# A change to a kernel

A Trainium2 kernel in Tile. Each change is traced through the code before it is run; then its result is given, and at the end why.

## The inputs

From the reference program:

~~~python
D_MODEL = 2048
BATCH = 1
SEQ = 512
DEPTH = 1
HEAD_DIM = 64
A_HEADS = 8
A_WIDTH = A_HEADS * HEAD_DIM
DILATED_PAIRS = ((128, 1), (512, 4), (2048, 16))
B_WIDTH = 512
CONV_WIDTH = 31
C_Q_HEADS = 16
C_KV_HEADS = 2
C_WIDTH = C_Q_HEADS * HEAD_DIM
C_WINDOW = 128
MIX_WIDTH = A_WIDTH + B_WIDTH + C_WIDTH
IN_WIDTHS = (A_WIDTH, A_WIDTH, A_WIDTH,
             B_WIDTH, B_WIDTH,
             C_WIDTH, C_KV_HEADS * HEAD_DIM, C_KV_HEADS * HEAD_DIM)
IN_WIDTH = sum(IN_WIDTHS)
D_FF = -(-(8 * D_MODEL) // (3 * 256)) * 256
BLOCK = 128
EPS = 1e-6
kernel_name = "hybrid_dilated_conformer_swa_sink_block"
_drawn_inputs = setup_inputs
def setup_inputs(seed: int = 0) -> dict:
    key = jax.random.key(seed)
    ks = jax.random.split(key, 17)
    f32 = jnp.float32
    nrm = lambda k, shp: jax.random.normal(k, shp, dtype=f32)
    return {
        "x": nrm(ks[0], (BATCH, SEQ, D_MODEL)),
        "norm1_g": 1.0 + 0.02 * nrm(ks[1], (DEPTH, D_MODEL)),
        "w_in": nrm(ks[2], (DEPTH, D_MODEL, IN_WIDTH)) * D_MODEL ** -0.5,
        "a_q_g": 1.0 + 0.02 * nrm(ks[3], (DEPTH, HEAD_DIM)),
        "a_k_g": 1.0 + 0.02 * nrm(ks[4], (DEPTH, HEAD_DIM)),
        "conv_w": nrm(ks[5], (DEPTH, CONV_WIDTH, B_WIDTH)) * CONV_WIDTH ** -0.5,
        "conv_b": 0.02 * nrm(ks[6], (DEPTH, B_WIDTH)),
        "conv_ln_g": 1.0 + 0.02 * nrm(ks[7], (DEPTH, B_WIDTH)),
        "conv_ln_b": 0.02 * nrm(ks[8], (DEPTH, B_WIDTH)),
        "c_q_g": 1.0 + 0.02 * nrm(ks[9], (DEPTH, HEAD_DIM)),
        "c_k_g": 1.0 + 0.02 * nrm(ks[10], (DEPTH, HEAD_DIM)),
        "c_sinks": 0.5 * nrm(ks[11], (DEPTH, C_Q_HEADS)),
        "w_out": nrm(ks[12], (DEPTH, MIX_WIDTH, D_MODEL)) * MIX_WIDTH ** -0.5,
        "norm2_g": 1.0 + 0.02 * nrm(ks[13], (DEPTH, D_MODEL)),
        "w_gate": nrm(ks[14], (DEPTH, D_MODEL, D_FF)) * D_MODEL ** -0.5,
        "w_up": nrm(ks[15], (DEPTH, D_MODEL, D_FF)) * D_MODEL ** -0.5,
        "w_down": nrm(ks[16], (DEPTH, D_FF, D_MODEL)) * D_FF ** -0.5,
    }
def setup_inputs(seed=0):
    import zlib
    import numpy as np
    out = dict(_drawn_inputs(seed))
    spreads = {}
    factors = {'norm1_g': 6.191,
     'a_q_g': 8.0,
     'a_k_g': 8.0,
     'conv_b': 17.287,
     'conv_ln_g': 35.366,
     'conv_ln_b': 36.42,
     'c_q_g': 8.0,
     'c_k_g': 8.0,
     'c_sinks': 200.0,
     'norm2_g': 12.438}
    for name, (base, spread) in spreads.items():
        noise = np.random.default_rng([zlib.crc32(name.encode()), seed]).standard_normal(out[name].shape)
        drawn = base * np.exp(spread * noise) if base else spread * noise
        out[name] = __import__('jax').numpy.asarray(drawn.astype(out[name].dtype))
    for name, factor in factors.items():
        out[name] = (out[name] * factor).astype(out[name].dtype)
    return out
~~~

## The kernel

This version passes the check below. Parts that the changes do not touch are left out, as marked.

~~~python
from collections import defaultdict
from contextlib import ExitStack
import concourse.bass as bass
import concourse.tile as tile
from concourse import mybir
from concourse._compat import with_exitstack
from concourse.masks import make_identity
F32 = mybir.dt.float32
F32R = mybir.dt.float32r
I32 = mybir.dt.int32
AF = mybir.ActivationFunctionType
ALU = mybir.AluOpType
P = 128
T = 512
NT = T // P
D = 2048
KT = D // P
HD = 64
HALF = (slice(0, HD), slice(HD, 2 * HD))
EPS = 1e-6
BIG = -1.0e30
NF = 44
F_CHUNKS = [44]
N_IN = 30
HEAD4 = 4
TAPS = 31
NB = 4
OUT_ORDER = (list(range(16)), [n + o for n in range(6) for o in (0, 8)] + [6, 7, 14, 15])
TAPS_FROM, TAPS_FAST, TAP_TICKS = 19, 47, 1.8
TAPS_2 = 6
V_AHEAD = 2
WARM = 8
PAUSE_FROM, TAP_PAUSE = 205, 9
SQ, KW, VD, TD, EV = 3, 4, 4, 2, 1
C_TICKS = (1, 6, 2, 2, 2, 2, 4, 1, 5)
A_TICKS = (0, 7, 2, 1, 3, 1, 3, 1, 2)
# ... lines 37 to 43 stand in the diff
SUMS_AT = {1: [(-4, -3, 0, 2)], 2: [(-5, -2, 1, 5), (-3, -1, 2, 6)]}
RAW_PLAIN = "22b sb 21 22a 11 sa 12".split()
RAW_BUFS = 7
RAW_EARLY = 5
SPLIT_BUFS = 3
X_AHEAD = 8
SPLIT_AHEAD = 2
ORDER = (5, 1, 7, 6, 2, 4, 3)
TH = T // 2
NJ = KT // 2
# ... lines 54 to 60 stand in the diff
N_DOWN = N_TURNED + 8
RINGS = {"22": ("22a", "x0", "22b"), "s": ("sa", "sb", "x1"), "21": ("21", "x2"), "1": ("11", "12", "x3")}
LAID = (5, 7, 6, 4, 3, 1, 2)
C_G1, C_G2, C_CW, C_CB, C_LG, C_LB, C_QK, C_SINK, C_ALL = 0, 16, 32, 156, 160, 164, 168, 172, 188
class Ticks:
    def __init__(self):
        self.now = 0
        self.due = defaultdict(list)
    def after(self, n, fn, *args):
        self.due[self.now + n].append((fn, args))
    def tick(self):
        for fn, args in self.due.pop(self.now, []):
            fn(*args)
        self.now += 1
    def drain(self):
        while self.due:
            self.tick()
class Heads(dict):
    def __init__(self, shared):
        super().__init__()
        self.shared = shared
    def __missing__(self, key):
        return self.shared[key]
@with_exitstack
def kernel_body(ctx: ExitStack, tc: tile.TileContext, xT, wi, wo, wgu, wd, cst_in, outT):
    nc = tc.nc
    cp = ctx.enter_context(tc.tile_pool(name="consts", bufs=1))
    wp = ctx.enter_context(tc.tile_pool(name="weights", bufs=1))
    sp = ctx.enter_context(tc.tile_pool(name="slots", bufs=N_SLOTS))
    xp = ctx.enter_context(tc.tile_pool(name="wide", bufs=1))
    ctx.enter_context(tc.manual_schedule())
    psum = {}
    def open_banks(**pools):
        if "stack" in psum:
            psum.pop("stack").close()
        psum["stack"] = ctx.enter_context(ExitStack())
        for name, bufs in pools.items():
            psum[name] = psum["stack"].enter_context(
                tc.tile_pool(name=f"{name}{len(pools)}", bufs=bufs, space=bass.MemoryType.PSUM))
    psum["tiles"] = ctx.enter_context(tc.tile_pool(name="tiles", bufs=COLUMN_BANKS, space=bass.MemoryType.PSUM))
    open_banks(banks=8 - COLUMN_BANKS)
    ticks = Ticks()
    def slot(name, dt=F32, cols=T):
        return sp.tile([P, cols], dt, name=name, tag="s")
    def wide(i, name, dt=F32):
        return xp.tile([P, 2 * T], dt, name=name, tag=f"x{i}")
    def bank(name, cols=T):
        return psum["banks"].tile([P, cols], F32, name=name, tag="b")
    def column(name):
        return psum["tiles"].tile([P, T], F32, name=name, tag="c")
    units = [wi[0][:, :T], wi[0][:, T:]] + [wi[u] for u in range(1, 2 * N_IN)]
    units += [wo[2 * n + half] for half in range(2) for n in OUT_ORDER[half]]
    entries, works = [], []
    sums = defaultdict(list)
    raws, held = {}, {}
    def take(buf, key, n=1024):
        assert buf not in held
        held[buf] = key
        if buf[0] == "x":
            raws[key] = (wide(int(buf[1]), f"w{key}"), n)
        else:
            raws[key] = (wp.tile([P, 1024], F32, name=f"w{key}", tag=f"raw{buf}", bufs=1), n)
        return raws[key][0]
    def drop(key):
        for buf in [b for b, k in held.items() if k == key]:
            held.pop(buf)
        return raws.pop(key)
    for u, unit in enumerate(units):
        entries.append((RAW_PLAIN[u % RAW_BUFS], u, [unit]))
        works.append((u, True, nc.vector))
# ... lines 131 to 134 left out
    def down_group(name, n, subs):
# ... lines 136 to 138 left out
        for ks in (("21", "22"), ("11",), ("12",)):
            for i in range(many):
                for k in ks:
                    entries.append((ring(k if k[0] == "2" else "1"), key[k, i], subs[i][k]))
        for i in range(many):
            into[i] = ring("s")
        def add(i, to, a, b, last=None):
            def go():
                out = raws[key[to, i]][0] if to == a else take(into[i], key[to, i], n)
# ... lines 148 to 152 left out
        for i in range(many):
            at_sum = FIRST_SUMS_AT[i] if name == "w0" else SUMS_AT[many][i]
            for d, args in zip(at_sum, (("s", "21", "22"), ("21", "21", "11"), ("s", "s", "11", "11"),
                                        ("s", "s", "12"))):
                sums[u + d].append(add(i, *args))
        for k, last in (("s", False), ("11", False), ("21", True), ("s", False), ("12", True), ("22", True), ("s", True)):
            works.extend((key[k, i], last, None) for i in range(many))
    def down_block(n, half, first, count, tiles=1):
        return [bass.AP(tensor=wd.tensor, offset=wd.offset + (n * P * NF + half * NP + first) * P,
                        ap=[[NF * P, P], *([[P * NF * P, tiles]] if tiles > 1 else ()), [1, count * P]])]
    def set_of(g):
        return (g + 1) // 2 % 2
# ... lines 165 to 167 left out
    for g in range(G_STEPS):
        down_group(f"w{g}", 8 * P, [{f"{i + 1}{k + 1}": wide_block(g, i, k, J_SET * set_of(g) + 2 * sub)
                                     for i in range(2) for k in range(2)} for sub in range(2)])
    for t in range(N_DOWN):
        if t < N_TURNED:
            subs = [(4 * (t % 2), BY * (t // 2) + i, 2, 4) for i in range(0, BY, 2)]
# ... lines 174 to 179 left out
    at = {"entry": 0, "split": 0, "use": 0}
# ... lines 181 to 221 left out
    def sums_now():
        for fn in sums.pop(at["use"], ()):
            fn()
    def next_unit(ahead=SPLIT_AHEAD, split=split_up_to):
# ... lines 226 to 230 left out
        return splits.pop(u)
# ... lines 232 to 238 left out
    def load_first(k):
        x = slot(f"x{k}")
        nc.sync.dma_start(x, xT[k])
        xs.append(x)
# ... lines 243 to 263 left out
    def stat_rows(out, src, rhs):
        for i in range(NT):
            nc.tensor.matmul(out[:, i], src[:, i * P:(i + 1) * P], rhs, start=True, stop=True)
    def turned_rows(src, name):
        b = bank(name)
        for i in range(NT):
# ... lines 270 to 273 left out
    def spread(src4, name, b=None):
        b = bank(name) if b is None else b
        for i in range(NT):
            nc.tensor.transpose(b[:, i * P:(i + 1) * P], src4[:, i:i + 1].to_broadcast([P, P]), ident)
        return b
    def small(name, cols=NT):
        return cp.tile([P, cols], F32, name=name, tag="small", bufs=24)
# ... lines 281 to 287 left out
    nc.gpsimd.iota(di, pattern=[[-1, T]], base=3 * P, channel_multiplier=1)
    di2 = slot("di2", I32)
    nc.gpsimd.iota(di2, pattern=[[0, NT], [-1, P]], base=0, channel_multiplier=1)
    def masks():
# ... lines 292 to 299 left out
        nc.vector.scalar_tensor_tensor(mult_a, df, 0.0, mult_a, op0=ALU.is_ge, op1=ALU.mult)
        nc.vector.tensor_scalar(bias_a, mult_a, 0.0, BIG, op0=ALU.is_equal, op1=ALU.mult)
        nc.vector.tensor_copy(df, di2)
        nc.vector.tensor_scalar(bias_c, df[:, :P], 0.0, BIG, op0=ALU.is_lt, op1=ALU.mult)
        nc.vector.tensor_scalar(later_keys, df[:, :P], 0.0, None, op0=ALU.is_gt)
        nc.vector.tensor_scalar(earlier, df[:, :2 * P], 0.0, None, op0=ALU.is_lt)
        for i in range(2):
            nc.vector.scalar_tensor_tensor(gqk[:, i:i + 1], col(C_QK + 2 * i), 8.0, col(C_QK + 2 * i + 1),
                                           op0=ALU.mult, op1=ALU.mult)
        nc.vector.tensor_scalar(nsink, cst[:, C_SINK:C_SINK + 16], -1.0, None, op0=ALU.mult)
    h_hi, h_lo = [], []
    for _ in range(WARM):
# ... lines 312 to 314 left out
    def scaled(x, g, tag, k):
        if k < N_WIDE:
            both = wide(k, f"{tag}{k}", F32R)
            hi, lo = both[:, :T], both[:, T:]
        else:
            hi, lo = slot(f"{tag}h{k}", F32R), slot(f"{tag}l{k}", F32R)
        nc.scalar.activation(hi, x, AF.Copy, scale=g)
        nc.vector.scalar_tensor_tensor(lo, x, g, hi.bitcast(F32), op0=ALU.mult, op1=ALU.subtract)
# ... lines 323 to 330 left out
    def token_scale(acc, n, name, b=None):
        if b is None:
            b = turned_rows(acc, name)
        else:
            stat_rows(b[:, :, None], acc, ones)
        v, r = small(name + "v"), small(name + "r")
        nc.vector.tensor_scalar(v, b, 1.0 / n, EPS, op0=ALU.mult, op1=ALU.add)
        nc.gpsimd.tensor_tensor(r, v, nhalf[:, :NT], op=ALU.pow)
        return v, r
# ... lines 340 to 346 left out
    for k in range(KT):
# ... lines 348 to 358 left out
        hi, lo = h_hl.pop(k)
        h_hi.append(hi)
        h_lo.append(lo)
        for i in range(NT):
            s = slice(i * P, (i + 1) * P)
            mm3(g4[i], hi[:, s], lo[:, s], wh[:, o:o + T], wl[:, o:o + T], k == 0, k == KT - 1)
        o += T
    xs = None
    c64 = cp.tile([P, NT], F32, name="c64")
    r1b = slot("r1b")
    v1, r1 = token_scale(ssum, D, "n1")
    nc.vector.tensor_scalar(c64, v1, HD * EPS, None, op0=ALU.mult)
# ... lines 371 to 394 left out
    def tap(j, i):
        w = TAPS - 1 - i
        c = col(C_CW + j * TAPS + w)
        if i == 0:
            yconv[j] = slot(f"y{j}")
            nc.vector.tensor_scalar(yconv[j], hconv[j], c, col(C_CB + j), op0=ALU.mult, op1=ALU.add)
        else:
            nc.vector.scalar_tensor_tensor(yconv[j][:, i:], hconv[j][:, :T - i], c, yconv[j][:, i:],
                                           op0=ALU.mult, op1=ALU.add)
        if i == TAPS - 1:
            hconv.pop(j)
# ... lines 406 to 414 left out
    def ln_mean():
# ... lines 416 to 418 left out
        for n in ("hi", "lo"):
            nc.tensor.matmul(b, part[:, :P], ln.pop(n), start=n == "hi", stop=n == "lo")
    def ln_center():
        b = ln.pop("mu")
# ... lines 423 to 428 left out
    def ln_var():
        ln["r"] = token_scale(ln.pop("s"), 512, "lv")[1]
    def ln_out(mix):
# ... lines 432 to 434 left out
        for j in range(NB):
            nc.scalar.activation(yconv[j], yconv[j], AF.Silu, bias=col(C_LB + j), scale=col(C_LG + j))
# ... lines 437 to 439 left out
    def head_scales(b, name, then):
        raw = slot(name + "raw")
        nc.scalar.copy(raw, b)
        def flip():
            b2 = bank(name + "f")
            for i in range(NT):
# ... lines 446 to 451 left out
        def total(sq):
            v = cp.tile([P, NT, 2], F32, name=name + "v", tag="hsv", bufs=3)
            nc.vector.tensor_reduce(v.rearrange("p a b -> p (a b)"), sq.rearrange("p (a b) -> p a b", b=HD),
                                    axis=mybir.AxisListType.X, op=ALU.add)
            nc.vector.tensor_add(v, v, c64[:, :, None].to_broadcast([P, NT, 2]))
            ticks.after(1, power, v)
        def power(v):
            r = cp.tile([P, NT, 2], F32, name=name + "r", tag="hsr", bufs=4)
# ... lines 460 to 480 left out
    def do_k(box, b, name, gi):
# ... lines 482 to 485 left out
        both = []
        def widen(r):
            wide = slot(name + "wide")
            nc.scalar.copy(wide.rearrange("p (a b c) -> p a b c", a=NT, b=2),
                           r[:, :, :, None].to_broadcast([P, NT, 2, HD]))
            ticks.after(1, flip, wide)
        def flip(wide):
            b2 = bank(name + "t")
            for i in range(NT):
                nc.tensor.transpose(b2[:, i * P:(i + 1) * P], wide[:, i * P:(i + 1) * P], ident)
            ticks.after(1, scale, b2)
        def scale(b2):
            for h in range(2):
                both.append(slot(f"{name}{h}"))
                nc.vector.scalar_tensor_tensor(both[h][HALF[h]], raw[HALF[h]], gqk[HALF[h], gi:gi + 1], b2[HALF[h]],
                                               op0=ALU.mult, op1=ALU.mult)
            ticks.after(1, twin)
        def twin():
            for h in range(2):
                nc.sync.dma_start(both[h][HALF[1 - h]], both[h][HALF[h]])
            ticks.after(TD, high)
        def high():
            box["k"] = [(slot(f"{name}h{h}", F32R), slot(f"{name}l{h}", F32R)) for h in range(2)]
            for h in range(2):
                nc.scalar.copy(box["k"][h][0], both[h])
            ticks.after(1, low)
        def low():
            for h, (hi, lo) in enumerate(box["k"]):
                nc.vector.tensor_sub(lo, both[h], hi.bitcast(F32))
            if gi == 1:
                box["k0"] = [slot(f"{name}0{h}", F32R, 2 * P) for h in range(2)]
                for k0, src in zip(box["k0"], both):
                    nc.scalar.copy(k0[:, :P], src[:, :P])
                    nc.vector.tensor_sub(k0[:, P:], src[:, :P], k0[:, :P].bitcast(F32))
    def load_v(box, j):
        name = f"av{j}"
        t = slot(name + "s")
        nc.sync.dma_start(t.rearrange("p (i c) -> p i c", i=NT),
                          bass.AP(tensor=vd.tensor, offset=vd.offset + j * P, ap=[[T, P], [P * T, NT], [1, P]]))
        src = t.rearrange("p (a b c) -> p a b c", a=NT, b=2)
        def high():
            box["v"] = [slot(f"{name}{h}", F32R).rearrange("p (a b c) -> p a b c", a=NT, b=2) for h in range(2)]
# ... lines 528 to 535 left out
    def do_v(box, b, name):
        vs = slot(name + "s")
        nc.vector.tensor_mul(vs, b, r1b)
        def flip():
            b2 = bank(name + "t")
            for i in range(NT):
                nc.tensor.transpose(b2[:, i * P:(i + 1) * P], vs[:, i * P:(i + 1) * P], ident)
            ticks.after(1, high, b2.rearrange("p (a b c) -> p a b c", a=NT, b=2))
        def high(src):
            box["v"] = [slot(f"{name}{h}", F32R).rearrange("p (a b c) -> p a b c", a=NT, b=2) for h in range(2)]
            full = slot(name + "w").rearrange("p (a b c) -> p a b c", a=NT, b=2)
# ... lines 547 to 550 left out
        def low(src, full):
            for h, v in enumerate(box["v"]):
                nc.vector.tensor_sub(v[:, :, 1 - h], src[:, :, h], v[:, :, h].bitcast(F32))
            step = slot(name + "d").rearrange("p (a b c) -> p a b c", a=NT, b=2)
            nc.vector.tensor_sub(step[:, 1:], full[:, :NT - 1], src[:, 1:])
            ticks.after(1, step_high, step)
        def step_high(step):
            box["dv"] = [slot(f"{name}d{h}", F32R).rearrange("p (a b c) -> p a b c", a=NT, b=2) for h in range(2)]
# ... lines 559 to 572 left out
    class Head:
# ... lines 574 to 580 left out
        def start(self, t0):
            _, _, step, s1, sx, s2, *_ = C_TICKS if self.grouped else A_TICKS
# ... lines 583 to 604 left out
        def top(self, u):
# ... lines 606 to 618 left out
            for i, k0, n, o in reversed(self.us[u]):
                if self.grouped and i:
                    continue
                other = with_kl if self.grouped else bias_a[:, T - n:]
                nc.vector.tensor_tensor_reduce(b[:, o:o + n], b[:, o:o + n], other,
                                               op0=ALU.add, op1=ALU.max, scale=1.0, scalar=-3.0e38,
# ... lines 625 to 627 left out
            if self.grouped:
                s = slice(0, NT)
            nc.vector.scalar_tensor_tensor(nm[:, s], mx[:, s], -1.0, rq[:, s, h], op0=ALU.mult, op1=ALU.mult)
            if self.grouped:
                nc.vector.tensor_scalar(nm, nm, nsink[:, self.number:self.number + 1], None, op0=ALU.min)
        def exps(self, u):
            b, rq, h, s = self.banks.pop(u), self.box["rq"], self.h, self.tiles(u)
            e = self.es[u] = self.es[0] if self.grouped and u else slot(f"{self.name}e{u}")
            for i, k0, n, o in self.us[u]:
                to, src, acc = e[:, o:o + n], b[:, o:o + n], {}
                if self.grouped:
                    to, src = e[:, i * P:(i + 1) * P], b[:, o + n - P:o + n]
                    acc = dict(accum_out=self.den[:, i:i + 1])
                nc.scalar.activation(to, src, AF.Exp, bias=self.nm[:, i:i + 1], scale=rq[:, i, h:h + 1], **acc)
            if self.grouped and u == 1:
                nc.scalar.activation(self.mx, self.nm, AF.Exp, bias=col(C_SINK + self.number))
        def norm(self, u):
            e, den, rd, s = self.es[u], self.den, self.rd, self.tiles(u)
            for i, k0, n, o in self.us[u]:
                nc.vector.scalar_tensor_tensor(e[:, o:o + n], e[:, o:o + n], 1.0, mult_a[:, T - n:],
                                               op0=ALU.mult, op1=ALU.mult, accum_out=den[:, i:i + 1])
            nc.vector.reciprocal(rd[:, s], den[:, s])
            for i, k0, n, o in self.us[u]:
                nc.gpsimd.tensor_scalar(e[:, o:o + n], e[:, o:o + n], rd[:, i:i + 1], None, op0=ALU.mult)
# ... lines 652 to 663 left out
    def attention(box, mi):
# ... lines 665 to 668 left out
        def head(h):
            one = Head("a", box, mi, h, None)
            one.stats(cp.tile([P, 4, NT], F32, name=f"{mi}{h}d", tag="soft", bufs=2))
# ... lines 672 to 722 left out
    def grouped_attention(two):
# ... lines 724 to 727 left out
        def heads(h):
            pair = [Head("c", box, mi, h, numbers[h]) for box, mi, numbers in two]
            name, box = pair[0].name, two[0][0]
            d = cp.tile([P, 4, 2, NT], F32, name=f"{name}d2", tag="softs", bufs=2)
# ... lines 732 to 734 left out
            def norm():
                _, top, den, rd = (d[:, i].rearrange("p k i -> p (k i)") for i in range(4))
                nc.vector.tensor_add(den, den, d[:, 0].rearrange("p k i -> p (k i)"))
                nc.vector.reciprocal(rd, den)
                for k, one in enumerate(pair):
                    own = one.es[0].rearrange("p (i k) -> p i k", k=P)
                    nc.gpsimd.tensor_mul(own, own, one.rd[:, :, None].to_broadcast([P, NT, P]))
# ... lines 742 to 757 left out
            def earlier_part(part, t, p):
                out = before[part, t] = slot(f"{name}b{part}{t}", F32R)
                o = 2 * P if t == 0 else 0
                nc.gpsimd.tensor_mul(out[:, o:].rearrange("p (i k) -> p i k", k=P),
                                     p[:, o:].bitcast(F32).rearrange("p (i k) -> p i k", k=P),
                                     later_keys[:, None].to_broadcast([P, (T - o) // P, P]))
# ... lines 764 to 805 left out
    def split_mix(name):
        if name not in m_hi:
            m = mix.pop(name)
# ... lines 809 to 812 left out
    vd = tc.dram_tile([NT, P, T], F32, name="vd")
    def keep_v(i, b):
        t = slot(f"vt{i}")
        nc.scalar.activation(t, b, AF.Copy, scale=r1[:, i:i + 1])
# ... lines 817 to 834 left out
    boxes, waiting = {}, []
    for name in PROJ[HEAD4:]:
# ... lines 837 to 850 left out
        elif what == "v":
# ... lines 852 to 854 left out
        if what == "q":
            if kind == "a":
                load_v(box, int(j))
                attention(boxes.pop(j), kind + j)
                continue
            waiting.append((box, kind + j, (int(j), int(j) + 8)))
# ... lines 861 to 865 left out
    ssum2 = slot("ssum2")
# ... lines 867 to 872 left out
    ops, opening_ops = {}, {}
    x2d = {n: tc.dram_tile([P, T], F32, name=f"x2d{n}") for n in range(KT)}
    hd = {j: tc.dram_tile([P, 7 * T], F32, name=f"hd{j}") for j in range(NJ)}
    for buf in ("x1", "x3"):
        held[buf] = "ops"
    def halves(t):
        return t[:, :TH], t[:, TH:]
    def operand(q, j, src):
        if q == 5 and j < N_WIDE:
            if j % 2 == 0:
                opening_ops[j] = wide(j + 1, f"h5_{j}", F32R)
            t = ops[q, j] = opening_ops[j - j % 2][:, j % 2 * T:(j % 2 + 1) * T]
        else:
            t = ops[q, j] = slot(f"h{q}_{j}", F32R)
        hi, lo = (by_block(v) for v in halves(t))
# ... lines 888 to 890 left out
        ticks.after(1, nc.sync.dma_start, hd[j][:, LAID.index(q) * T:(LAID.index(q) + 1) * T], t.bitcast(F32))
    def by_block(v):
        return v.rearrange("p (b a c) -> p a b c", b=2, c=32)
    h2, tops = {}, {}
    def residual(n, b, half):
        if half == 0:
            t = x2[n] = xr.pop(n)
# ... lines 898 to 906 left out
    def scale_x2(n):
        t = x2.pop(n)
        h2[n], sq = slot(f"h2_{n}"), slot(f"sr{n}")
        nc.scalar.activation(h2[n], t, AF.Copy, scale=col(C_G2 + n))
        if n < KT - 1:
            nc.scalar.activation(sq if n else ssum2, t, AF.Square)
            ticks.after(1, add_x2, n, sq)
        else:
            nc.vector.tensor_add(ssum2, ssum2, h2.pop("square"))
            ticks.after(1, nc.scalar.activation, sq, t, AF.Square)
            add_x2(n, sq)
    def add_x2(n, sq):
        j = n % NJ
        eng = nc.gpsimd if n < KT - 2 else nc.vector
        if n < NJ:
            tops[j] = slot(f"ta{j}")
            (h11, h12), n1 = halves(h2[j]), tops[j][:, :TH]
            eng.tensor_sub(n1, h11, h12)
            ticks.after(1, operands, j, (1, h11), (5, n1))
        else:
            (h11, h12), (h21, h22) = halves(h2.pop(j)), halves(h2.pop(n))
            ta, tb = tops.pop(j), slot(f"tb{j}")
            n3, (n2, n4) = ta[:, TH:], halves(tb)
            eng.tensor_sub(n3, h12, h22)
            eng.tensor_sub(n2, n3, h11)
            eng.tensor_add(n4, n2, h21)
            if n < KT - 1:
                ticks.after(1, operands, j, (7, n3), (6, n2), (2, h21))
                ticks.after(2, operands, j, (4, n4), (3, h22))
            else:
                ticks.after(0, operands, j, (7, n3), (6, n2))
                ticks.after(1, eng.tensor_add, ssum2, ssum2, sq)
                ticks.after(2, operands, j, (2, h21), (4, n4), (3, h22))
        if n == NJ - 1:
            ticks.after(1, nc.vector.tensor_add, ssum2, ssum2, sq)
        elif n == KT - 2:
            h2["square"] = sq
        elif 0 < n < KT - 1:
            ticks.after(1, eng.tensor_add, ssum2, ssum2, sq)
    def operands(j, *made):
        for q, src in made:
            operand(q, j, src)
    def split_rows(k):
        for name in ROWS[k:k + 3]:
            if name in mix:
                split_mix(name)
    def first_two(half, *ns):
        two = [((bank if i else column)(f"o{half}_{n}"), *next_unit(SPLIT_AHEAD - i)) for i, n in enumerate(ns)]
        for kk in range(8):
            k = 8 * half + kk
            row = ROWS[k]
            while row not in m_hi and row not in mix:
                ticks.tick()
            split_rows(k)
            s = slice(kk * P, (kk + 1) * P)
            for b, wh, wl in two:
                mm3(b, wh[:, s], wl[:, s], m_hi[row], m_lo[row], kk == 0, kk == 7)
            ticks.tick()
        for i, n in enumerate(ns):
            residual(n, two[i][0], half)
            if half == 0:
                load_x(i + 2)
    load_x(0)
    load_x(1)
    late.append(True)
    for half in range(2):
        for i, n in enumerate(OUT_ORDER[half]):
            if i < 2:
                if i == 0:
                    first_two(half, *OUT_ORDER[half][:2])
                continue
            if half == 1 and i == 2:
                split_up_to(at["use"] + 1)
                ticks.drain()
                b = None
                open_banks(banks=4 - COLUMN_BANKS, high=2)
            b = column(f"o{half}_{n}")
            wh, wl = next_unit()
            for kk in range(8):
                k = 8 * half + kk
                row = ROWS[k]
                while row not in m_hi and row not in mix:
                    ticks.tick()
                split_rows(k)
                s = slice(kk * P, (kk + 1) * P)
                mm3(b, wh[:, s], wl[:, s], m_hi[row], m_lo[row], kk == 0, kk == 7)
                if kk % 4 == 3 or (half == 1 and n == KT - 1 and kk % 2):
                    ticks.tick()
            residual(n, b, half)
            if half == 0:
                load_x(i + 2)
                if i >= 8 and ROWS[i] in mix:
                    split_mix(ROWS[i])
        for row in ROWS[8 * half:8 * half + 8]:
            if half == 0:
                m_hi.pop(row), m_lo.pop(row)
# ... lines 1003 to 1014 stand in the diff
    flip = [1]
    def run(queue):
        for fn, *args in queue.pop(0) if queue else ():
            fn(*args)
    def later(n, fn, *args, queue=evacs):
        while len(queue) <= n:
            queue.append([])
        queue[n].append((fn, *args))
    class Block:
        def __init__(self, name, m):
            self.name = name
            self.banks = dict(zip((5, 1, 7, 6), outs if m == 0 else (outs[3], outs[1], outs[2], outs[0])))
            self.banks.update({3: self.banks[5], 4: self.banks[7], 2: self.banks[1]})
        def multiply(self, q, w, xs, first=0, last=True):
            wh, wl = w
            b = self.banks[q]
            at = [(x, slice(j * P, (j + 1) * P)) for j, x in enumerate(xs, first)]
            if q == 3 and getattr(self, "tail", False):
                terms = [(w, x[:, part], s) for w, part in ((wh, slice(0, TH)), (wh, slice(TH, T)), (wl, slice(0, TH)))
                         for x, s in at]
                for n, (lhs, rhs, s) in enumerate(terms):
                    nc.tensor.matmul(b[:, :TH], lhs[:, s], rhs, start=False, stop=n == len(terms) - 1,
                                     skip_group_check=True)
                later(0, self.done, q)
                return
            begin = first == 0 and q in (5, 1, 6, 7)
            for low in ((0, 1) if flip[0] else (1, 0)):
                for x, s in at:
                    out, lhs, rhs = (b[:, TH:], wl, x[:, :TH]) if low else (b, wh, x)
                    nc.tensor.matmul(out, lhs[:, s], rhs, start=begin, stop=last and low == flip[0] and x is xs[-1],
                                     skip_group_check=True)
                    begin = False
            flip[0] = 1 - flip[0]
            if last:
                later(0, self.done, q)
        def both(self, q, out):
            nc.vector.tensor_reduce(out, self.banks[q].rearrange("p (a b) -> p b a", a=2),
                                    axis=mybir.AxisListType.X, op=ALU.add)
        def add(self, q, out, first=None, sign=nc.vector.tensor_add):
            main, rest = halves(self.banks[q])
            sign(out, out if first is None else first, main)
            sign(out, out, rest)
    class Pair:
        def __init__(self, p):
            self.name, self.p = f"f{p}", p
        def load(self, side, d):
            t = slot(f"{self.name}{side}")
            nc.sync.dma_start(t.rearrange("p (k a x) -> p k a x", k=2, a=4),
                              bass.AP(tensor=d.tensor, offset=d.offset + self.p % 2 * P * 64,
                                      ap=[[64, P], [P * T, 2], [32 * T, 4], [1, 64]]))
            setattr(self, side, t)
        def sums1(self):
            self.ta, self.tb = slot(f"{self.name}ta"), slot(f"{self.name}tb")
            (c12, c21), (c22, c11), (n1, n3) = halves(self.l), halves(self.r), halves(self.ta)
            nc.gpsimd.tensor_sub(n1, c11, c12)
            nc.gpsimd.tensor_sub(n3, c12, c22)
        def sums2(self):
            (c12, c21), (c22, c11) = halves(self.l), halves(self.r)
            (n1, n3), (n2, n4) = halves(self.ta), halves(self.tb)
            nc.gpsimd.tensor_sub(n2, n3, c11)
            nc.gpsimd.tensor_add(n4, n2, c21)
        def piece(self, at, src):
            n = src.shape[-1] // TH
# ... lines 1078 to 1081 left out
            for k in range(n):
                q, s = LAID[at + k], slice(k * TH, (k + 1) * TH)
                t = slot(f"a{q}_{self.p}", F32R)
# ... lines 1085 to 1087 left out
                later(0, nc.sync.dma_start, od[self.p][:, (at + k) * T:(at + k + 1) * T], t.bitcast(F32),
                      queue=extras)
# ... lines 1090 to 1100 left out
    yd = {n: tc.dram_tile([2, P, T], F32, name=f"yd{n}") for n in range(0, KT, 2)}
    def load_y(t):
        if N_TURNED <= t < N_DOWN:
            for n in (t - N_TURNED, t - N_TURNED + 8):
                y[n], x2[n] = slot(f"y{n}"), slot(f"x2_{n}")
                d = yd[n - n % 2]
                nc.sync.dma_start(y[n].rearrange("p (k a x) -> p k a x", k=2, a=4),
                                  bass.AP(tensor=d.tensor, offset=d.offset + n % 2 * P * 64,
                                          ap=[[64, P], [P * T, 2], [32 * T, 4], [1, 64]]))
                nc.sync.dma_start(x2[n], x2d[n])
    class Turned:
# ... lines 1112 to 1121 left out
        def multiply(self, i, sub, w, xs):
            wh, wl = (v.rearrange("p (n j d) -> p j n d", n=4, j=2) for v in w)
            to = [b.rearrange("p (n d) -> p n d", n=4) for b in self.banks(i)]
            lows, highs = slice(TH, T), slice(0, TH)
# ... lines 1126 to 1128 left out
            for n, (h, j, x, v) in enumerate(todo):
                nc.tensor.matmul(to[h], x[:, h * P:(h + 1) * P], v[:, j], start=sub == 0 and h not in started,
                                 stop=sub == 1 and n in (len(todo) - 1, len(todo) - 1 - len(xs)))
                started.add(h)
            if sub == 1:
                later(0, self.done, ORDER[i], self.banks(i))
        def pair(self, name):
            return [slot(f"{name}{h}") for h in range(2)]
        def done(self, q, banks):
            y, name = self.y, f"Y{self.t}"
            y11, y12, y21, y22 = (y.get(k) for k in ("11", "12", "21", "22"))
            for h, b in enumerate(banks):
                if q == 5:
                    if self.first:
                        for k in ("12", "22"):
                            y.setdefault(k, []).append(slot(f"{name}_{k}{h}"))
# ... lines 1145 to 1149 left out
                elif q == 1:
                    if self.first:
                        y.setdefault("11", []).append(slot(f"{name}_11{h}"))
# ... lines 1153 to 1157 left out
                elif q == 7:
                    if self.first:
                        y.setdefault("21", []).append(slot(f"{name}_21{h}"))
# ... lines 1161 to 1164 left out
                elif q == 6:
# ... lines 1166 to 1173 left out
            if q == 6:
# ... lines 1175 to 1177 left out
                for h in range(2):
                    later(2, nc.gpsimd.tensor_sub, y22[h], y22[h], self.u[h], queue=extras)
                self.u = None
            if self.last:
                for part in {2: ("11",), 4: ("21",), 3: ("12", "22")}.get(q, ()):
                    for half in range(2):
                        n = 2 * self.turns if self.t % 2 else (0, 0, 0, 0, 0, 1, 1, 2)[self.turns]
                        later(n, self.turn, part, half, queue=extras)
                        self.turns += 1
        def turn(self, at, half):
            z = slot(f"z{self.t}_{at}{half}")
            to = z.rearrange("p (b h c) -> p b h c", b=8, h=2)
            for h in range(2):
                nc.vector.transpose(to[:, :, h], self.y[at][h][:, half * TH:(half + 1) * TH].rearrange("p (c b) -> p b c", b=8))
            n = 8 * (at[0] == "2") + 4 * (self.t % 2) + 2 * half
            later(0, nc.sync.dma_start, yd[n][int(at[1]) - 1], z, queue=extras)
            if half == 1:
                self.y.pop(at)
    class Wide(Turned):
        def __init__(self, g, before):
            self.g, self.at, self.first = g, 7 * g, g % 2 == 0
            self.t = f"w{g}"
            self.y, self.u = ({}, []) if self.first else (before.y, before.u)
            self.zd = None if self.first else [tc.dram_tile([2, P, T], F32, name=f"zd{g}_{k}") for k in range(2)]
        def done(self, q, banks):
            y, u, name = self.y, self.u, f"G{self.g}"
            if self.first:
                if q in (5, 1, 7):
                    new = y[{5: "12", 1: "11", 7: "21"}[q]] = self.pair(f"{name}_{q}")
                    for t, b in zip(new, banks):
                        (nc.vector.tensor_copy if q == 1 else nc.scalar.copy)(t, b)
                if q == 7:
                    y["22"] = self.pair(f"{name}_22")
                    for t, b, y12 in zip(y["22"], banks, y["12"]):
                        nc.vector.tensor_sub(t, b, y12)
                if q == 6:
                    u.extend(self.pair(f"{name}u"))
                    for t, b, y11 in zip(u, banks, y["11"]):
                        nc.vector.tensor_add(t, y11, b)
            else:
                for to, op in {5: (("12", nc.vector.tensor_add), ("22", nc.vector.tensor_sub)),
                               1: (("u", nc.vector.tensor_add), ("11", nc.vector.tensor_add)),
                               7: (("21", nc.vector.tensor_add), ("22", nc.vector.tensor_add)),
                               6: (("u", nc.vector.tensor_add),)}.get(q, ()):
                    for t, b in zip(u if to == "u" else y[to], banks):
                        op(t, t, b)
            if q in (2, 4, 3):
                for t, b in zip(y[{2: "11", 4: "21", 3: "12"}[q]], banks):
                    nc.vector.tensor_add(t, t, b)
            if self.first:
                return
            def shift(to, op):
                for t, v in zip(y[to], u):
                    op(t, t, v)
                if to == "12":
                    u.clear()
            if q == 6:
                shift("22", nc.gpsimd.tensor_sub)
                later(0, shift, "21", nc.gpsimd.tensor_sub, queue=extras)
                later(1, shift, "12", nc.gpsimd.tensor_add, queue=extras)
            for part in {6: ("22",), 2: ("11",), 4: ("21",), 3: ("12",)}.get(q, ()):
                later(1, self.finish, part, queue=extras)
            if q == 3:
                for k, at in enumerate(PIECES_AT):
                    one = Pair(self.g - 1 + k)
                    later(1, one.load, "r", self.zd[1], queue=extras)
                    later(4, one.load, "l", self.zd[0], queue=extras)
                    for n, piece in zip(at, (one.sums1, one.sums2, one.piece3, one.piece4, one.piece1, one.piece2)):
                        later(n, piece, queue=extras)
        def finish(self, at):
            y, half = self.y.pop(at), int(at[1]) - 1
# ... lines 1249 to 1261 stand in the diff
    class Down(Block):
        def __init__(self, t):
            super().__init__(f"d{t}", t % 2)
            self.n = t - N_TURNED
            self.tail = t == N_DOWN - 1
            pair = (self.n, self.n + 8)
            self.y1, self.y2 = [y.pop(n) for n in pair]
            for n, into in zip(pair, (self.y1, self.y2)):
                later(1, nc.gpsimd.tensor_add, into, into, x2.pop(n), queue=extras)
        def store(self, n, t, cols):
            def go():
                nc.sync.dma_start(outT[n][:, cols], t[:, cols])
            if self.tail:
                go()
            else:
                later(0, go, queue=extras)
        def done(self, q):
            one, two = slice(0, TH), slice(TH, T)
            if q == 1:
                self.u = slot(f"{self.name}u")
                self.u1, self.u2 = halves(self.u)
                self.both(1, self.u1)
            elif q == 7:
                self.add(7, self.y2[:, two])
                self.add(5, self.y2[:, two], sign=nc.vector.tensor_sub)
                if self.tail:
                    nc.vector.tensor_add(self.y1[:, two], self.y1[:, two], self.banks[5][:, TH:])
            elif q == 6:
                self.add(6, self.u2, self.u1)
                order = [(nc.gpsimd.tensor_sub, self.y2, two), (nc.gpsimd.tensor_sub, self.y2, one),
                         (nc.gpsimd.tensor_add, self.y1, two)]
                if self.tail:
                    order[:2] = order[1::-1]
                for op, t, cols in order:
                    op(t[:, cols], t[:, cols], self.u2)
                self.u = self.u1 = self.u2 = None
                self.store(self.n + 8, self.y2, two)
            elif q != 5:
                t, n, cols = {2: (self.y1, self.n, one), 4: (self.y2, self.n + 8, one), 3: (self.y1, self.n, two)}[q]
                if self.tail and q == 3:
                    nc.vector.tensor_add(t[:, cols], t[:, cols], self.banks[3][:, :TH])
                else:
                    self.add(q, t[:, cols])
                self.store(n, t, cols)
    def load_act(q, pairs):
        for j in pairs:
# ... lines 1308 to 1318 stand in the diff
        t = g - G_STEPS
        turned = 0 <= t < N_TURNED
        if t < 0:
            blk = Wide(g, blk)
        else:
            blk = (Turned if turned else Down)(t)
        for i, q in enumerate(ORDER):
            sums_now()
            run(evacs)
            for sub in range(BY // 2 if t < N_TURNED else 1):
                w = next_unit()
                if t < 0:
                    first = J_SET * set_of(g) + 2 * sub
                    blk.multiply(i, sub, w, [ops[q, j] for j in range(first, first + 2)])
                    if ticks.due:
                        ticks.tick()
                elif turned:
                    first = BY * (t // 2) + 2 * sub
# ... lines 1337 to 1354 stand in the diff
                    acts.pop((q, j))
# ... lines 1356 to 1361 stand in the diff
                    later(1 if t % 2 else 0, load_act, q2, [j], queue=extras)
                del rest[:n]
            if i == (5 if turned else 3):
                load_y(t + 1)
            run(extras)
    while evacs or extras:
        run(evacs)
        run(extras)
    ticks.drain()
def _layout(i):
    import numpy as np
    f = {k: np.asarray(v) for k, v in i.items()}
    x = f["x"][0]
    xT = np.ascontiguousarray(x.T).reshape(KT, P, T)
    w = f["w_in"][0].reshape(KT, P, -1)
    at = {"a": {"q": 0, "k": 512, "v": 1024}, "b": {"u": 1536, "g": 2048}, "c": {"k": 3584, "v": 3712}}
    tiles = []
    for name in PROJ:
        kind, what, j = name[0], name[1], int(name[2:] or 0)
        if kind + what == "cq":
            o = 2560 + HD * j
            tiles.append([*range(o, o + HD), *range(o + 8 * HD, o + 9 * HD)])
        else:
            o = at[kind][what] + P * j
            tiles.append(range(o, o + P))
    cols = np.concatenate([np.asarray(list(t)) for t in tiles])
    w = w[:, :, cols].reshape(KT, P, N_IN, P)
    head = w[:, :, :HEAD4].reshape(8, 2, P, HEAD4, P).transpose(0, 2, 1, 3, 4).reshape(8, P, 1024)
    rest = w[:, :, HEAD4:].reshape(2, 8, P, N_IN - HEAD4, P).transpose(3, 0, 2, 1, 4).reshape(-1, P, 1024)
    wi = np.concatenate([head, rest])
    rows = []
    for name in ROWS:
        kind, j = name[0], int(name[1:])
        if kind == "c":
            o = 1024 + HD * j
            rows += [*range(o, o + HD), *range(o + 8 * HD, o + 9 * HD)]
        else:
            o = (512 if kind == "b" else 0) + P * j
            rows += range(o, o + P)
    wo = f["w_out"][0][np.asarray(rows)].reshape(2, 8, P, KT, P)
    wo = np.ascontiguousarray(wo.transpose(3, 0, 2, 1, 4)).reshape(2 * KT, P, 1024)
    gu = [f[n][0].reshape(2, 8, P, NF, P).transpose(3, 0, 2, 1, 4) for n in ("w_gate", "w_up")]
    wgu = np.ascontiguousarray(np.stack(gu, axis=1)).reshape(4 * NF, P, 1024)
    wd, at = [], 0
    for n in F_CHUNKS:
        part = f["w_down"][0][at * P:(at + n) * P].reshape(n, P, KT, P)
        wd.append(part.transpose(2, 1, 0, 3).reshape(-1))
        at += n
    wd = np.concatenate(wd).reshape(NF * P, D)
    def per_channel(v, n):
        return v.reshape(n, P).T
    def per_dim(v):
        return np.tile(v, 2)[:, None]
    cst = np.concatenate([
        per_channel(f["norm1_g"][0], KT), per_channel(f["norm2_g"][0], KT),
        f["conv_w"][0].T.reshape(NB, P, TAPS).transpose(1, 0, 2).reshape(P, NB * TAPS),
        per_channel(f["conv_b"][0], NB), per_channel(f["conv_ln_g"][0], NB), per_channel(f["conv_ln_b"][0], NB),
        per_dim(f["a_q_g"][0]), per_dim(f["a_k_g"][0]), per_dim(f["c_q_g"][0]), per_dim(f["c_k_g"][0]),
        np.broadcast_to(f["c_sinks"][0], (P, 16)),
    ], axis=1)
    assert cst.shape == (P, C_ALL)
    return {"xT": xT, "wi": wi, "wo": wo, "wgu": wgu, "wd": wd, "cst": np.ascontiguousarray(cst)}
def kernel(**inputs):
    import numpy as np
# ... lines 1426 to 1429 left out
    args = [nc.dram_tensor(n, a.shape, mybir.dt.from_np(a.dtype), kind="ExternalInput").ap()
            for n, a in arrays.items()]
    out = nc.dram_tensor("out_T", (KT, P, T), F32, kind="ExternalOutput").ap()
    with tile.TileContext(nc) as tc:
        kernel_body(tc, *args, out)
    r = run_bass_kernel_spmd(nc, [arrays], core_ids=[0])
    got = r.results[0]["out_T"].reshape(D, T)
    return np.ascontiguousarray(got.T).reshape(1, T, D)
~~~

## The check

Each version is built for the chip and then run in the instruction-level simulator with its race detector on. The run must end, and the outputs must be finite and agree with the reference within bounds. A version can fail by a data race, a semaphore race, a deadlock, NaN or inf, wrong values, a read of memory that it has not written, or a refusal by the build. The simulator fills memory that was never written with NaN and refuses most reads of bytes that still belong to an earlier tile. Tile gives a tile its slot at its first write; tiles of one tag take their slots in the order in which the code first writes them, while other ready work may be reordered; a deadlock over slots is found when the kernel is built.

## Change 1, to the kernel above

~~~diff
--- before.py
+++ after.py
@@ -37,7 +37,7 @@
 PROJ = ("av0 av1 av2 av3 bu0 bg0 bu1 bg1 cv ck cq0 cq3 cq1 cq5 bu2 "
         "bg2 cq2 cq7 ak2 cq4 cq6 bu3 bg3 ak0 aq0 ak1 aq1 aq2 ak3 aq3").split()
 ROWS = "c0 c3 c1 c5 c2 c7 c4 c6 a0 a1 b2 b1 b0 b3 a2 a3".split()
-N_SLOTS = 67
+N_SLOTS = 68
 N_WIDE = 4
 COLUMN_BANKS = 2
 FIRST_SUMS_AT = [(-4, -2, 1, 5), (-2, -1, 2, 6)]
@@ -54,7 +54,9 @@
 NP = NF // 2
 G_STEPS = NP
 J_SET = NJ // 2
-PIECES_AT = ((5, 6, 2, 6, 6, 7), (6, 7, 4, 7, 8, 11))
+KEEP = (5, 1)
+LOADS = 3
+PIECES_AT = ((5, 5, 4, 5, 6, 7), (6, 6, 5, 6, 8, 11))
 BY = 4
 TURNED = 16
 N_TURNED = 2 * TURNED // BY
@@ -1003,12 +1005,13 @@
     m_hi = m_lo = r1b = mult_a = bias_a = bias_c = mask_c = later_keys = earlier = None
     n2 = {}
     outs = [(bank if i < 4 - COLUMN_BANKS else column)(f"out{i}") for i in range(4)]
-    def norm2():
+    def norm2a():
+        n2["s"] = slot("ssum2b")
+        for v, to in zip(halves(ssum2), halves(n2["s"])):
+            nc.vector.tensor_copy(by_block(to), v.rearrange("p (a b c) -> p a b c", b=2, c=32))
+    def norm2b():
         b = psum["high"].tile([P, 1024], F32, name="n2s", tag="h")
-        by_rows = slot("ssum2b")
-        for v, to in zip(halves(ssum2), halves(by_rows)):
-            nc.vector.tensor_copy(by_block(to), v.rearrange("p (a b c) -> p a b c", b=2, c=32))
-        n2["r"] = token_scale(by_rows, D, "n2", b[:, :NT])[1]
+        n2["r"] = token_scale(n2.pop("s"), D, "n2", b[:, :NT])[1]
     acts = {}
     od = {p: tc.dram_tile([P, 7 * T], F32, name=f"od{p}") for p in range(NP)}
     evacs, extras = [], []
@@ -1249,13 +1252,16 @@
             s, z = slot(f"s{self.g}_{at}"), slot(f"z{self.g}_{at}")
             gate = psum["high"].tile([P, 1024], F32, name=f"s{self.g}n{at}", tag="h")
             to = z.rearrange("p (b h c) -> p b h c", b=8, h=2)
+            args = []
             for h, t in enumerate(y):
                 both = t.rearrange("p (f m d) -> p f m d", f=2, m=2)
                 cols = slice(h * TH, (h + 1) * TH)
                 act, out = (v[:, cols].rearrange("p (f d) -> p f d", f=2) for v in (gate, s))
                 scale = n2["r"][:, 2 * half + h:2 * half + h + 1]
                 nc.scalar.activation(act, both[:, :, 0], AF.Silu, scale=scale)
-                nc.vector.scalar_tensor_tensor(out, both[:, :, 1], scale, act, op0=ALU.mult, op1=ALU.mult)
+                args.append((h, cols, act, out, scale, both[:, :, 1]))
+            for h, cols, act, out, scale, up in args:
+                nc.vector.scalar_tensor_tensor(out, up, scale, act, op0=ALU.mult, op1=ALU.mult)
                 nc.vector.transpose(to[:, :, h], s[:, cols].rearrange("p (c b) -> p b c", b=8))
             later(0, nc.sync.dma_start, self.zd[at[0] == at[1]][{"12": 0, "21": 1, "22": 0, "11": 1}[at]], z,
                   queue=extras)
@@ -1308,11 +1314,11 @@
             acts[q, j] = slot(f"a{q}_{j}", F32R)
             at = LAID.index(q)
             nc.sync.dma_start(acts[q, j].bitcast(F32), od[j][:, at * T:(at + 1) * T])
-    def load_ops(q, which):
-        for j in range(J_SET * which, J_SET * (which + 1)):
-            ops[q, j] = slot(f"h{q}_{j}", F32R)
-            at = LAID.index(q)
-            nc.sync.dma_start(ops[q, j].bitcast(F32), hd[j][:, at * T:(at + 1) * T])
+    def load_op(q, j):
+        ops[q, j] = slot(f"h{q}_{j}", F32R)
+        at = LAID.index(q)
+        nc.sync.dma_start(ops[q, j].bitcast(F32), hd[j][:, at * T:(at + 1) * T])
+    loads = []
     blk = None
     rest = [(q, j) for q in ORDER for j in range(TURNED, NP)]
     for g in range(G_STEPS + N_DOWN):
@@ -1337,18 +1343,19 @@
                     blk.multiply(i, sub, w, [acts[q, j] for j in range(first, first + 2)])
                 else:
                     blk.multiply(q, w, [acts[q, j] for j in range(TURNED, NP)])
-            if g == 0 and i == 2:
-                norm2()
+            if g == 0 and i in (2, 5):
+                (norm2a if i == 2 else norm2b)()
             if t < 0 and (g % 2 == 0 or t == -1):
                 for j in range(J_SET * set_of(g), J_SET * (set_of(g) + 1)):
-                    ops.pop((q, j))
+                    if q not in KEEP or t >= -2:
+                        ops.pop((q, j))
+                        if 0 < g and t < -1:
+                            loads.append((load_op, q, J_SET * (1 - set_of(g)) + j % J_SET))
+                    if t == -1:
+                        loads.append((load_act, q, [j % J_SET]))
                 if g == 0 and i == 0:
                     held.pop("x1"), held.pop("x3")
                     opening_ops.clear()
-                if t == -1:
-                    later(1, load_act, q, range(BY), queue=extras)
-                elif g:
-                    later(1, load_ops, q, 1 - set_of(g), queue=extras)
             elif turned and t % 2:
                 first = BY * (t // 2)
                 for j in range(first, first + BY):
@@ -1356,6 +1363,9 @@
                 first += BY
                 if first < TURNED:
                     later(1, load_act, q, range(first, first + BY), queue=extras)
+            for fn, *args in loads[:LOADS]:
+                later(1, fn, *args, queue=extras)
+            del loads[:LOADS]
             if N_TURNED - 2 <= t < N_TURNED:
                 n = 4 - (t % 2 == 0)
                 for q2, j in rest[:n]:
~~~

### Trace

1. The hunks, in order.
 - `N_SLOTS` 67→68: one more [128,512] F32 buffer under tag "s".
 - `KEEP = (5, 1)`, `LOADS = 3`, new `PIECES_AT`: retention of operands, load rate, timing of the `Pair` steps.
 - `norm2` split into `norm2a` (VectorE copies into slot "ssum2b", held in `n2["s"]`) and `norm2b` (PSUM "h" tile, `token_scale`).
 - `finish`: both activations are issued before both `scalar_tensor_tensor`/`transpose` pairs. It touches gate (tag "h"), `s` and `z`.
 - `load_ops` becomes `load_op(q, j)`, and a list `loads` is added.
 - Main loop: `norm2a` at i=2 and `norm2b` at i=5 of g=0. `ops.pop` is made conditional on `KEEP`. Loads are collected in `loads`. The `held.pop`/`opening_ops.clear()` lines are unchanged.
 - Up to three queued loads per turn go out through `later(1, ...)`.

2. `norm2a`/`norm2b`. `n2["s"]` is written over both halves at g=0, i=2 and popped at i=5. `ssum2` is complete before i=2 only if its last `ticks.after` additions have been issued by then. `add_x2` for n=15 issues its addition one tick later, and the loop ticks per sub while `ticks.due`, so four ticks pass in i=0 and i=1, and the line before i=2's norm is later still. The reader `finish` runs first for g=1 (g=0 returns at `if self.first: return`), after `n2["r"]` exists. `b[:, :NT]` lies in a "high" bank. This place is sound.

3. `finish`. For h=0 and h=1, `act` is `gate[:, cols]` with columns 0..255 and 256..511, and `out` takes the same columns of `s`. Nothing overlaps. The tuple keeps `scale` and `up` per h, so the second loop uses the right ones. Both halves of gate sit in one PSUM bank; ScalarE writing h=1 beside VectorE reading h=0 would collide, but Tile serializes same-bank accesses of two engines, and the new order puts both writes first anyway. Each `scalar_tensor_tensor` has one PSUM input (`act`) and one SBUF input, which the PSUM rule of one tensor input allows.

4. Sets over g. `set_of(g) = (g+1)//2 % 2` gives g=0:0, 1:1, 2:1, 3:0, 4:0, 5:1, ..., 20:0, 21:1. At g=2, i=0 and i=1 (q=5, 1) nothing is popped or loaded. Then i=2..6 append four each and send three each: the remainder is 1, 2, 3, 4, 5. At g=3, i=0 sends three and i=1 the last two. `later(1)` executes them at the end of the following turn, so the last q=3 load runs at the end of g=3, i=2, and q=3 is used at i=6. For q=7, three loads are queued at g=2 i=2 and one at i=3; they run by the end of i=4, before g=3, i=2. No `KeyError` follows.

5. The end. At g=20 (t=-2) all seven q are popped in set 0, and 28 loads of set 1 are appended, of which 21 are sent; 7 remain (three of q=4, four of q=3). At g=21 these go at i=0 (4,4,4), i=1 (3,3,3) and i=2 (the last q=3 tile plus two acts), the last running at the end of i=3, before q=4 at i=5 and q=3 at i=6. For q=5 and 1 the reload replaces an entry already resident; `hd` holds the same bytes, since `operand` stores every q. This is redundant but harmless. The activations' loads start behind them in the same list.

6. Which memory do the kept q=5 operands occupy? `operand` says: `if q == 5 and j < N_WIDE: if j % 2 == 0: opening_ops[j] = wide(j + 1, f"h5_{j}", F32R)`. With `N_WIDE = 4`, j=0 and 1 are halves of a tile of tag "x1" and j=2 and 3 halves of one of tag "x3". Pool "wide" has `bufs=1`, so each tag has one buffer. The others of q=5 (j=4..7) and all of q=1 are in tag "s".

7. Who else takes x1 and x3? `for buf in ("x1", "x3"): held[buf] = "ops"` fences them, and `take` has `assert buf not in held`, then `if buf[0] == "x": raws[key] = (wide(int(buf[1]), ...), n)`. `RINGS` puts "x1" in ring "s" and "x3" in ring "1"; the groups w0..w21 draw from these rings for `into[i] = ring("s")` and for the entries of 11 and 12. The body of `ring` is left out, but the rings have only three and three members, and each group asks for two from "s" and four from "1".

8. Is the fence kept as long as the operands now live? After g=0, i=0 the unchanged lines run: `held.pop("x1"), held.pop("x3")` and `opening_ops.clear()`. Before the change, the loop just above had popped `ops[5, 0..3]`, so the last reader of both wide tiles lay behind. Now `if q not in KEEP or t >= -2` is `5 not in KEEP` = false and -22 >= -2 = false: the four entries stay.

9. Later reads of the same tiles. At g=3, i=0, q=5, `first = J_SET * 0 + 2 * sub`, and `blk.multiply(i, sub, w, [ops[q, j] for j in range(first, first + 2)])` reads `ops[5, 0..3]`, views of the tiles in x1 and x3. No `load_op` has replaced them: for q=5 it is appended only at g=20. The same views are read at g=4, 7, 8, ..., 19, 20.

10. Does clearing `opening_ops` release them? Reads through views count as uses of the tile, as elsewhere in this code: `box["v"]` stores only `slot(...).rearrange(...)`. So the wide tiles are still live, with accessors down to g=20.

11. The collision. A weight tile of tag x1 or x3 taken during the early groups must be written into the single buffer. Its first write waits for the release of `h5_0` or `h5_2`, which depends on the TensorE matmuls of g=20. Those matmuls come behind the matmuls of the earlier groups that need that very weight tile, and matmuls run in program order. The weight waits for the release, the release for later matmuls, these for the weight. The extra "s" slot does not help, since the tags differ.

12. Slots of tag "s". Retaining q=1 set 0 and q=5 set 1 costs at most eight buffers in steady state beyond the former 28, while g=0 had up to 52 operands resident. The full total cannot be formed from the printed lines.

13. Weighing. The slot budget is only possible trouble. The x1/x3 cycle is certain on every schedule, because the fence falls at g=0 while the views are read until g=20. It arises on slot allocation, so the build should find a deadlock before any value is computed. Forecast: deadlock.

Verdict before the run: it deadlocks (chance of passing: 6 in 100).

### Result

The version deadlocked.

~~~text
DeadlockException: Deadlock detected!
Tile w('12', 'w0', 0)_5915 (needed by I-5916, InstDMACopy from kernel.py::189) is waiting for a slot of tag 'x3' of pool 'wide' (bufs=1); all of that tag's slots are held by h5_2_5284.
If the tiles on a line above must be live at the same time, raise bufs= for their tag or give some of them another tag.
  line 1443, in kernel: with tile.TileContext(nc) as tc:
~~~

## Trying a fix

Step 11 found it, with steps 6 and 8. In the message, `w('12', 'w0', 0)` waits for tag `x3` (`bufs=1`), held by `h5_2`, whose kept views are multiplied until g=20. The set-0 entries of q=5 must leave `wide` at g=0 and return in "s" slots.

~~~diff
--- before.py
+++ after.py
@@ -1348,8 +1348,10 @@
             if t < 0 and (g % 2 == 0 or t == -1):
                 for j in range(J_SET * set_of(g), J_SET * (set_of(g) + 1)):
-                    if q not in KEEP or t >= -2:
+                    if q not in KEEP or t >= -2 or (q, g) == (5, 0):
                         ops.pop((q, j))
                         if 0 < g and t < -1:
                             loads.append((load_op, q, J_SET * (1 - set_of(g)) + j % J_SET))
+                    elif (q, g) == (5, 2):
+                        loads.append((load_op, q, j - J_SET))
                     if t == -1:
                         loads.append((load_act, q, [j % J_SET]))
~~~

At g=0, i=0 the four wide views go before x1 and x3 are reused. At g=2 their copies in `hd` are queued: three leave at i=0, one at i=1, all run by i=2, before g=3 reads them. Later loads keep their timing. From then on q=5 and q=1 stay resident. The risk is tag "s": 36 operands, ten accumulators, eight `Pair` tiles and the pieces likely stay under 68, but left-out lines may add some. Chance of passing: 77 in 100.

The patched version passed the check.

The patched version passed, so the cycle over x3 is gone and the s-slots sufficed; it was not run on a chip. It cures the fault and gives up only keeping q=5, set 0 from g=0 to g=3: four loads return it. The try's "must leave `wide` at g=0" is too strong: placing those entries in "s" slots at the start is another place to mend, untried; dropping 5 from `KEEP` is another.

## Why change 1 failed

The deciding rule is Tile's: a buffer goes to a later tile of its tag only after the last use of the tile it holds. The Python table `held` says only which buffers `take` may use and shortens no lifetime. Before the change, `ops.pop((q, j))` at g=0, i=0 came unconditionally ahead of `held.pop("x1"), held.pop("x3")`, so no later matmul read those tiles.

On a chip. The build stops while the instructions are being ordered, so no program exists and nothing reaches a chip.

The trace in hindsight. The forecast was right, and by the real cause. Step 8 decided it; steps 6, 9 and 11 supply the placement, the late reads and the cycle. Step 12's "at most eight" holds as a bound: the failing version's steady state is 32 operands in tag "s" against 28 before, as four more sit in "wide". The patched version keeps 36 there and passed, which settles the slot doubt for it. Step 7 noted that the body of `ring` is left out; the message confirms that x3 is reused by w0. Whether x1 would also block was not run.

To carry over. When a change keeps some tiles live longer, find the pool and tag each one sits in, including special cases by index, and, where the tag has no other free buffer, check that no work ahead of the last read needs a later tile of that tag. A hand-written release that comes before that read, as `held.pop` does here, is a sign to look for such work.
